# A change to a kernel

A Trainium2 kernel in raw Bass. Each change is traced through the code before it is run; then its result is given, and at the end why.

## The inputs

From the reference program:

~~~python
D_MODEL = 1024
BATCH = 1
SEQ = 1024
DEPTH = 2
N_MIXERS = 2
N_SB = (DEPTH + 1) // 2
N_MLA = DEPTH // 2
HEAD_DIM = 64
N_SB_HEADS = 12
N_MLA_HEADS = 12
MLA_Q_RANK = 768
MLA_KV_RANK = 256
MLA_NOPE = 64
MLA_ROPE = 32
MLA_QK = MLA_NOPE + MLA_ROPE
MLA_V = 64
N_MEM = 256
N_MEM_HEADS = 4
MEM_HEAD_DIM = 64
MEM_Q = N_MEM_HEADS * MEM_HEAD_DIM
MIX_WIDTH = N_SB_HEADS * HEAD_DIM + MEM_Q
SB_IN = 3 * N_SB_HEADS * HEAD_DIM + MEM_Q
MLA_IN = MLA_Q_RANK + MLA_KV_RANK + MLA_ROPE + MEM_Q
D_FF = -(-8 * D_MODEL // (3 * 256)) * 256
Q_BLOCK = 128
ROPE_THETA = 10000.0
EPS = 1e-6
kernel_name = "hybrid_stickbreak_mla_memory_swiglu"
_drawn_inputs = setup_inputs
def setup_inputs(seed: int = 0) -> dict:
    key = jax.random.key(seed)
    ks = iter(jax.random.split(key, 32))
    def w(shape, fan_in, extra=1.0):
        return jax.random.normal(next(ks), shape, jnp.float32) * (fan_in ** -0.5) * extra
    def gain(shape):
        return 1.0 + 0.05 * jax.random.normal(next(ks), shape, jnp.float32)
    res_scale = (2.0 * DEPTH) ** -0.5
    x = jax.random.normal(next(ks), (BATCH, SEQ, D_MODEL), jnp.float32)
    mem = jax.random.normal(next(ks), (BATCH, N_MEM, D_MODEL), jnp.float32)
    offset = jax.random.randint(next(ks), (BATCH, 1), 0, 1024, dtype=jnp.int32)
    positions = offset + jnp.arange(SEQ, dtype=jnp.int32)[None, :]
    return {
        "x": x,
        "mem": mem,
        "positions": positions,
        "ln_attn": gain((DEPTH, D_MODEL)),
        "w_out": w((DEPTH, MIX_WIDTH, D_MODEL), MIX_WIDTH, res_scale),
        "ln_mem": gain((DEPTH, D_MODEL)),
        "w_mem_kv": w((DEPTH, D_MODEL, 2 * MEM_Q), D_MODEL),
        "g_qn_mem": gain((DEPTH, MEM_HEAD_DIM)),
        "g_kn_mem": gain((DEPTH, MEM_HEAD_DIM)),
        "ln_ffn": gain((DEPTH, D_MODEL)),
        "w_ffn_gu": w((DEPTH, D_MODEL, 2 * D_FF), D_MODEL),
        "w_ffn_down": w((DEPTH, D_FF, D_MODEL), D_FF, res_scale),
        "sb_w_in": w((N_SB, D_MODEL, SB_IN), D_MODEL),
        "mla_w_in": w((N_MLA, D_MODEL, MLA_IN), D_MODEL),
        "mla_q_norm": gain((N_MLA, MLA_Q_RANK)),
        "mla_w_q_up": w((N_MLA, MLA_Q_RANK, N_MLA_HEADS * MLA_QK), MLA_Q_RANK),
        "mla_kv_norm": gain((N_MLA, MLA_KV_RANK)),
        "mla_w_kv_up": w((N_MLA, MLA_KV_RANK, N_MLA_HEADS * (MLA_NOPE + MLA_V)), MLA_KV_RANK),
        "mla_g_qn": gain((N_MLA, MLA_QK)),
        "mla_g_kn": gain((N_MLA, MLA_QK)),
    }
def setup_inputs(seed=0):
    import zlib
    import numpy as np
    out = dict(_drawn_inputs(seed))
    spreads = {}
    factors = {'ln_attn': 3.249,
     'ln_mem': 8.0,
     'g_qn_mem': 8.0,
     'g_kn_mem': 8.0,
     'mla_q_norm': 8.0,
     'mla_kv_norm': 8.0,
     'mla_g_qn': 8.0,
     'mla_g_kn': 8.0}
    for name, (base, spread) in spreads.items():
        noise = np.random.default_rng([zlib.crc32(name.encode()), seed]).standard_normal(out[name].shape)
        drawn = base * np.exp(spread * noise) if base else spread * noise
        out[name] = __import__('jax').numpy.asarray(drawn.astype(out[name].dtype))
    for name, factor in factors.items():
        out[name] = (out[name] * factor).astype(out[name].dtype)
    return out
~~~

## The kernel

This version passes the check below. Parts that the changes do not touch are left out, as marked.

~~~python
from contextlib import ExitStack
import concourse.bass as bass
import numpy as np
from concourse import mybir
P = 128
F32 = mybir.dt.float32
F32R = mybir.dt.float32r
I32 = mybir.dt.int32
ALU = mybir.AluOpType
ACT = mybir.ActivationFunctionType
AX = mybir.AxisListType.X
D = 1024
S = 1024
ND, NS = D // P, S // P
HALF = 512
DEPTH = 2
HD = 64
# ... lines 18 to 20 left out
QK = NOPE + ROPE
Q_RANK, KV_RANK = 768, 256
MEM, MEM_HEADS = 256, 4
MEM_Q = MEM_HEADS * HD
FF = 2816
NF = FF // P
# ... lines 27 to 30 left out
BASE = 16512
HT_AT = BASE
CONST_AT = HT_AT + 2 * ND * S * 4
WORK_AT = CONST_AT + 5 * 1024
X_AT = 229344 - NS * D * 4
class Memory:
    def __init__(self, nc, at, end):
        self.nc, self.at, self.end = nc, at, end
# ... lines 39 to 44 left out
class Phase(ExitStack):
# ... lines 46 to 48 left out
    def semaphore(self, name):
# ... lines 50 to 56 left out
def as_f32(ap):
    return ap.bitcast(F32)
def product3(pe, out, l_hi, l_lo, r_hi, r_lo, first, last):
    pe.matmul(out, l_hi, r_hi, start=first, stop=False, skip_group_check=True)
    pe.matmul(out, l_hi, r_lo, start=False, stop=False, skip_group_check=True)
    return pe.matmul(out, l_lo, r_hi, start=False, stop=last, skip_group_check=True)
def make_constants(nc, k):
    with Phase(nc) as ctx:
        made = ctx.semaphore("const_made")
# ... lines 66 to 92 left out
def project_and_swiglu(nc, tag, k, x, x_dram, x_att, a_dram, ot_dram, w_out, gain, w_gu, w_down, ht, psum, store_to):
    KB = 1024
    def place(name, at, shape, dtype=F32, base=WORK_AT, end=X_AT):
        return Memory(nc, base + int(at * KB), end)(f"{tag}_{name}", shape, dtype)
    NH = ND // 2
    NU = NF
# ... lines 99 to 108 left out
    b11, b21, b22, b12 = (place(n, at, [P, NH, HALF]) for n, at in (("b11", 0), ("b21", 8), ("b22", 28), ("b12", 74)))
    t2 = [place(f"t2_{c}", at, [P, HALF]) for c, at in enumerate((100, 102, 104.5, 82))]
# ... lines 111 to 113 left out
    s1, s2, s3, s4 = (place(f"s{n + 1}", 64 + 2 * n, [P, NH, P]) for n in range(4))
    p1, u2, u3, u4 = (place(n, at, [P, HALF]) for n, at in (("p1", 16), ("u2", 18), ("u3", 80), ("u4", 82)))
    cs = [place(f"c{q}", 72 + 2 * q, [P, HALF]) for q in range(4)]
    gate = [place(f"gate{q}", 2 * q, [P, HALF]) for q in range(4)]
    hid = place("hid", 8, [P, 2, S])
    def operand(name, at, base, end):
        return {h: place(f"{name}_{h}", at + 8 * (h == "lo"), [P, NH, HALF], F32R, base, end) for h in ("hi", "lo")}
    B11, B21, T2, T1 = (operand(n, 16 * i, HT_AT, CONST_AT) for i, n in enumerate(("B11", "B21", "T2", "T1")))
# ... lines 122 to 133 stand in the diff
    mix_bank = lambda n: n if n < 8 else n - 8
    evac_bank = lambda g, m: m % 4 if g == 0 else 2 + m % 5
    TURNS = (0, 4, 1, 5, 2, 6, 3, 7)
    def b_raw(g, c):
        return ((b11, b21), (b12, b22))[g][c // NH][:, c % NH, :]
    def stationary(n, s):
        first, second = slice(0, P), slice(P, 2 * P)
        return (raw[s][:, 0:NH, first], raw[s][:, NH:ND, first], s2[:], s1[:], s3[:], s4[:], raw[s][:, NH:ND, second])[n]
    PRODUCTS = 7
    FROM_S = {2: 2, 3: 1, 4: 3, 5: 4}
    FREED = {1: 1, 2: 2, 3: 3, 4: 5, 5: 6, 6: 7}
    C_READY = (1, 5, 6, 7)
    C_AT = (0, 3, 1, 2)
    QUARTERS = ((0, 0), (0, 1), (1, 0), (1, 1))
    LAST = NU - 1
    def hidden(q):
        fq, h = QUARTERS[q]
        return hid[:, fq, h * HALF:(h + 1) * HALF]
    with Phase(nc) as ctx:
        sem = lambda n: ctx.semaphore(f"{tag}_{n}")
        x_in = [sem(f"x_in{t}") for t in range(NS)]
        w_in, o_in = [sem(f"w_in{s}") for s in range(2)], [sem(f"o_in{s}") for s in range(3)]
        (g_in, w_hi_done, w_lo_done, o_hi_done, o_lo_done, w_used, made, mixed, squared, root, inverse, normed, turned,
         b_raw_done, b_hi, b_lo, t1_made, t2_made, t3_made, t4_made, x_out) = (
            sem(n) for n in ("g_in", "w_hi_done", "w_lo_done", "o_hi_done", "o_lo_done", "w_used", "made", "mixed",
                             "squared", "root", "inverse", "normed", "turned", "b_raw_done", "b_hi", "b_lo", "t1_made",
                             "t2_made", "t3_made", "t4_made", "x_out"))
        gu_in = [sem(f"gu_in{s}") for s in range(2)]
# ... lines 162 to 218 stand in the diff
                sp.dma_start(w_raw[c % 2][:], w_out[c * P:(c + 1) * P, :]).then_inc(w_in[c % 2], 16)
                if c >= 3:
# ... lines 221 to 231 left out
            for t in range(6, NS):
                sp.wait_ge(mixed, 2 * (t + 1))
                sp.dma_start(x_att[t * P:(t + 1) * P, :], x[:, t, :]).then_inc(x_out, 16)
# ... lines 235 to 237 left out
            load_gu(0, 1)
# ... lines 239 to 270 stand in the diff
                u = 2 * i + b
                a11, a12 = stationary(0, b), stationary(1, b)
                a21, a22 = raw[b][:, 0:NH, P:2 * P], stationary(6, b)
                pool.wait_ge(gu_in[b], 16 * (i + 1))
                for n, (out, left, right, op) in enumerate(((s1, a21, a22, ALU.add), (s2, s1[:], a11, ALU.subtract),
                                                            (s3, a11, a21, ALU.subtract), (s4, a12, s2[:], ALU.subtract))):
                    if n == 0 and not first:
                        pool.wait_ge(op_lo_done, PRODUCTS * (u - 1) + 4)
                    if n == 1:
                        pool.wait_ge(s_made, 4 * u + 1)
                    if n == 2 and not first:
                        pool.wait_ge(op_lo_done, PRODUCTS * (u - 1) + 5)
                    if n == 3:
                        pool.wait_ge(s_made, 4 * u + 2)
# ... lines 285 to 304 stand in the diff
            pool.wait_ge(w_used, 7)
            sums(0, 0, True)
            pool.wait_ge(t2_made, NH)
            for c in range(NH):
                pool.wait_ge(t1_made, c + 1)
                pool.tensor_tensor(b12[:, c, :], b22[:, c, :], b12[:, c, :], ALU.subtract).then_inc(t3_made, 1)
                pool.wait_ge(t2_made, c + 1)
# ... lines 312 to 318 stand in the diff
                u = 2 * i + b
# ... lines 320 to 323 left out
                if not first:
                    act.wait_ge(product_made, PRODUCTS * (u - 1) + n + 1)
# ... lines 326 to 337 left out
            def unit(i, b, first, last):
                following = (i, 1) if b == 0 else (i + 1, 0)
                first_product(i, b, first and b == 0)
                for n in range(PRODUCTS):
                    if not (last and b == 1):
                        upper_op(*following, n)
                    if b == 0 and n in (1, 4, 5, 6):
                        silu(i, (1, 4, 5, 6).index(n), first)
# ... lines 346 to 363 stand in the diff
                    act.wait_ge(squared, t)
                act.activation(junk[:], x[:, t, :], ACT.Square, accum_out=ss[:, t:t + 1]).then_inc(squared, 1)
            def deviations(g):
                act.wait_ge(squared, 4 * (g + 1))
                act.activation(std[:, four(g)], ss[:, four(g)], ACT.Sqrt, bias=k["eps"][:, 0:1],
                               scale=1.0 / D).then_inc(root, 1)
# ... lines 370 to 430 left out
            for n in range(PRODUCTS):
                upper_op(0, 1, n)
                if n in silu_after:
                    silu(0, silu_after.index(n), True)
            unit(0, 1, True, False)
# ... lines 436 to 442 stand in the diff
                for t in tiles:
                    dve.wait_ge(x_in[t], 16)
                    for half in range(2):
                        n, cols = 2 * t + half, slice(half * HALF, (half + 1) * HALF)
                        dve.wait_ge(made, n + 1)
                        dve.tensor_tensor(x[:, t, cols], psum[mix_bank(n)][:], x[:, t, cols], ALU.add).then_inc(mixed, 1)
# ... lines 449 to 458 left out
                dve.tensor_tensor(op["lo"][:, c, :], src, as_f32(op["hi"][:, c, :]), ALU.subtract).then_inc(b_lo, 1)
# ... lines 460 to 471 left out
            def unit(i, b, first, last, lowers=True):
                u = 2 * i + b
                following = (i, 1) if b == 0 else (i + 1, 0)
                for n in range(PRODUCTS):
# ... lines 476 to 491 left out
                    elif n == 5:
                        free(i, b, 1, first)
                        combine(cs[1], psum[5], u4, ALU.add)
                    elif n == 6:
                        free(i, b, 2, first)
                        dve.wait_ge(combined, PRODUCTS * u + 4)
# ... lines 498 to 516 stand in the diff
                                  ALU.subtract).then_inc(o_lo_done, 1)
            mix((0, 1, 2, 3))
# ... lines 519 to 544 left out
            for n in range(2, PRODUCTS):
# ... lines 546 to 558 left out
                else:
                    dve.wait_ge(combined, 4)
# ... lines 561 to 564 left out
                lower_op(0, 1, n)
            unit(0, 1, True, False)
# ... lines 567 to 590 stand in the diff
                u = 2 * i + b
                pe.wait_ge(op_lo_done, PRODUCTS * u + n + 1)
                if not first:
                    if n == 0:
                        pe.wait_ge(p1_done, u)
                    else:
                        pe.wait_ge(combined, PRODUCTS * (u - 1) + FREED[n])
                for c in range(NH):
                    if first:
                        pe.wait_ge(b_lo, 4 * n + c + 1)
                    last = product3(pe, psum[n][:], op_hi[n][:, c, :], op_lo[n][:, c, :],
                                    moving[n]["hi"][:, c, :], moving[n]["lo"][:, c, :], c == 0, c == NH - 1)
                last.then_inc(product_made, 1)
            def step(i, first, last):
# ... lines 605 to 629 stand in the diff
                pe.wait_ge(normed, 4 * (g + 1))
                if g == 0:
# ... lines 632 to 645 left out
            for wave, ns in enumerate((range(8), range(8, 12), range(12, 16))):
                for c in range(ND):
                    pe.wait_ge(w_lo_done, c + 1)
                    pe.wait_ge(o_lo_done, c + 1)
                    for n in ns:
# ... lines 651 to 653 left out
                        cols, rows = slice(half * HALF, (half + 1) * HALF), slice(t * P, (t + 1) * P)
# ... lines 655 to 668 left out
            for n in range(2, PRODUCTS):
                product(0, 0, n, True)
            for n in range(PRODUCTS):
                product(0, 1, n)
# ... lines 673 to 679 stand in the diff
                 query_scale=None):
        self.nc, self.k, self.jobs, self.causal, self.ring = nc, k, jobs, causal, ring
        self.keys_of, self.blocks_of, self.scores, self.values, self.store = keys_of, blocks_of, scores, values, store
# ... lines 683 to 694 left out
        (self.scores_made, self.raw_max, self.nmax_done, self.exp_done, self.inv_done, self.rows_done,
         self.turned, self.hi_done, self.split_done, self.pv_made, self.tmp_done, self.out_done) = (
            ctx.semaphore(f"{tag}_{n}") for n in (
                "scores_made", "raw_max", "nmax_done", "exp_done", "inv_done", "rows_done", "turned",
                "hi_done", "split_done", "pv_made", "tmp_done", "out_done"))
        self.stored = [ctx.semaphore(f"{tag}_stored{s}") for s in range(2)]
        self.ns, self.nj = 4 * len(jobs), len(jobs)
        self.first = [sum(blocks_of(half) for _, half in jobs[:n]) for n in range(len(jobs) + 1)]
# ... lines 703 to 706 left out
        steps, made, exps, inverses, rows = [], 0, 0, 0, 0
# ... lines 708 to 754 left out
        step = ("V",) + self.of(tau)
# ... lines 756 to 876 left out
    def sync(self, sp, turn=0):
        for n, (h, half) in enumerate(self.jobs):
            sp.wait_ge(self.out_done, 1 + turn * self.nj + n + 1)
            sp.dma_start(self.store(h, half, turn), self.o_out[n % 2][:]).then_inc(self.stored[n % 2], 16)
    def finish(self, sp, turns=1):
# ... lines 882 to 887 left out
def memory_heads(nc, tag, k, x, x_dram, ln, mem_dram, ln_mem, w_kv, g_q, g_k, w_q, ht, psum, ot_dram, ahead):
    KB = 1024
    def place(name, at, shape, dtype=F32):
        return Memory(nc, WORK_AT + at * KB, X_AT)(f"{tag}_{name}", shape, dtype)
    NM = MEM // P
    NKH, NQH = NM * MEM_HEADS, NS * MEM_HEADS
    QG = NQH // 2
# ... lines 895 to 921 left out
        sem = lambda n: ctx.semaphore(f"{tag}_{n}")
# ... lines 923 to 1062 left out
                    dve.scalar_tensor_tensor(ht["lo"][:, c, group(g)], psum[n % 4][:], gcol[:, c:c + 1],
                                             as_f32(ht["hi"][:, c, group(g)]), ALU.mult, ALU.subtract).then_inc(lo_done, 1)
# ... lines 1065 to 1093 left out
                dve.scalar_tensor_tensor(mt["lo"][:, c, :], psum[c % 4][:, 0:MEM], mcol[:, c:c + 1],
                                         as_f32(mt["hi"][:, c, :]), ALU.mult, ALU.subtract).then_inc(m_lo, 1)
# ... lines 1096 to 1197 left out
        at = Attend(nc, ctx, f"{tag}a", mem, psum, k, jobs, lambda tile: MEM, lambda half: MEM // P, False, scores,
                    lambda h, j: v[:, j, h, :],
                    lambda h, half, turn: ot_dram[SB_Q + h * HD:SB_Q + (h + 1) * HD, half * HALF:(half + 1) * HALF],
                    mem, 4, psum["pair"], plan=[8]+[min(32,8+2*(t+1)) for t in range(16)], extras=ahead.extras)
# ... lines 1202 to 1224 left out
        self.raw, self.hi, self.lo, self.sources, self.extras = raw, hi, lo, sources, extras
# ... lines 1226 to 1259 left out
    rows = w_in_dram.rearrange("(c p) n -> p c n", p=P)
# ... lines 1261 to 1263 left out
    out_bank, bank = psum[6], psum[7]
# ... lines 1265 to 1267 left out
    NC = len(chained)
# ... lines 1269 to 1281 left out
        sem = lambda n: ctx.semaphore(f"{tag}_{n}")
# ... lines 1283 to 1290 left out
        stored = [sem(f"stored{s}") for s in range(2)]
# ... lines 1292 to 1311 left out
            def store(g):
                for n, c in enumerate((1, 0)):
                    sp.wait_ge(out_done, 2 * g + n + 1)
                    row = g * P if c else (g + 1) * P - P
                    sp.dma_start(ot_dram[bass.ds(row, P), c * HALF:(c + 1) * HALF], o_out[n][:]).then_inc(stored[n], 16)
# ... lines 1317 to 1338 left out
            def step(t, g, last):
                if t < NB:
                    f = first_col[t]
                    pool.wait_ge(run_hi_done, NB * g + t + 1)
                    wait(pool, sums_made, g, NB, t - NR + 3)
                    pool.tensor_tensor(run_lo[t % NR][:, f:HALF], run[t % NR][:, f:HALF],
                                       as_f32(run_hi[t % NR][:, f:HALF]), ALU.subtract).then_inc(run_split, 1)
                if not last:
                    for i, c in LOWER.get(t, ()):
                        lower(i, c, g + 2)
# ... lines 1349 to 1382 left out
            def step(t, g, last):
                if t < NB:
                    f, s = first_col[t], soft[t % NA]
                    act.wait_ge(abs_done, NB * g + t + 1)
                    act.activation(s[:, f:HALF], s[:, f:HALF], ACT.Exp, scale=-1.0).then_inc(exp_done, 1)
                if exists(t + 1, g, last):
                    magnitude(t + 1, g)
                if t < NB:
                    act.wait_ge(exp_done, NB * g + t + 1)
                    act.activation(s[:, f:HALF], s[:, f:HALF], ACT.Ln, bias=1.0).then_inc(soft_done, 1)
                b = t - LAG_U
                if exists(b, g, last):
                    f = first_col[b % NB]
                    act.wait_ge(sums_made, NB * g + b + 1)
                    wait(act, pv_made, g, NB, b - NW + 1)
                    act.activation(wt[b % NW][:, f:HALF], psum[b % NZ][:, f:HALF], ACT.Exp).then_inc(weight_done, 1)
                beside(t, g, last)
# ... lines 1400 to 1468 left out
            def step(t, g, last):
                if t < NB:
                    f, r = first_col[t], run[t % NR]
                    dve.wait_ge(soft_done, NB * g + t + 1)
                    wait(dve, run_split, g, NB, t - NR + 1)
                    dve.scalar_tensor_tensor(r[:, f:HALF], psum[t % NZ][:, f:HALF], 0.0,
                                             soft[t % NA][:, f:HALF], ALU.max, ALU.add).then_inc(sp_done, 1)
                b = t - 1
                if exists(b, g, last):
                    f, r = first_col[b % NB], run[b % NR]
                    if b % NB in chained:
                        dve.wait_ge(run_added, NC * g + n_chained[b % NB] - (NC if b < 0 else 0))
                    else:
                        dve.wait_ge(sp_done, NB * g + b + 1)
                    wait(dve, sums_made, g, NB, b - NR + 3)
                    dve.tensor_copy(run_hi[b % NR][:, f:HALF], r[:, f:HALF]).then_inc(run_hi_done, 1)
                if t in chained:
                    fn, r = first_col[t - 2], run[t % NR]
                    dve.wait_ge(sp_done, NB * g + t + 1)
                    dve.tensor_tensor(r[:, fn:HALF], r[:, fn:HALF], run[(t - 2) % NR][:, fn:HALF],
                                      ALU.add).then_inc(run_added, 1)
                b = t - LAG_PV + 0
                if b % NB in END and exists(b, g, last):
                    n = END[b % NB]
                    dve.wait_ge(pv_made, NB * g + b + 1)
                    wait(dve, stored[n], g, 16, -16 if b < 0 else 0)
                    dve.tensor_copy(o_out[n][:], out_bank[:]).then_inc(out_done, 1)
                beside(t, g, last)
# ... lines 1497 to 1603 left out
def latent_inputs(nc, tag, k, w_dram, q_gain, kv_gain, positions, g_q, g_k, ht, cq, ckv, table, k_rot, k_ss, at, psum, wk):
    H = ROPE // 2
    NQ, NK, KVW = Q_RANK // P, KV_RANK // P, KV_RANK + ROPE
    PW = Q_RANK // 2
# ... lines 1608 to 1622 left out
    rows = w_dram.rearrange("(c p) n -> c p n", p=P)
# ... lines 1624 to 1626 left out
        sem = lambda n: ctx.semaphore(f"{tag}_{n}")
# ... lines 1628 to 1685 left out
                    dve.scalar_tensor_tensor(dst["lo"][:, c, cols], psum[6 + n % 2][:], gcol[:, col:col + 1],
                                             as_f32(dst["hi"][:, c, cols]), ALU.mult, ALU.subtract).then_inc(lo_done, 1)
# ... lines 1688 to 1820 left out
def latent_heads(nc, tag, k, w_q_up, w_kv_up, g_k, cq, ckv, table, k_rot, k_ss, at, psum, ot_dram):
# ... lines 1822 to 1824 left out
    G, HT, H = NS * 2, NS // 2, ROPE // 2
# ... lines 1826 to 1860 left out
    with Phase(nc) as ctx:
# ... lines 1862 to 1873 left out
        sem = lambda n: ctx.semaphore(f"{tag}_{n}")
# ... lines 1875 to 1883 left out
        bank = psum[7]
# ... lines 1885 to 1936 left out
                pool.tensor_tensor(wk["lo"][:], wk_raw[:], as_f32(wk["hi"][:]), ALU.subtract).then_inc(wk_lo, 1)
# ... lines 1938 to 1959 left out
                pool.tensor_tensor(qt["lo"][:, h, columns(half)], q32[:, h, columns(half)], as_f32(qt["hi"][:, h, columns(half)]), ALU.subtract).then_inc(q_split, 1)
            def step(what, g):
                kind, n = what.split()[0], what.split()[-1]
                if kind == "ksq":
                    square_keys(int(n), g)
                elif kind == "krot":
                    rotate_keys(int(n), g)
                elif kind == "qlo":
                    lower_scaled(int(n), g)
                elif kind == "wq":
                    lower_queries(int(n), g + 1)
                elif kind == "wk":
                    lower_keys(g + 1)
                elif kind == "v0":
                    lower_values(0, 2 * g)
                elif kind == "v1":
                    lower_values(1, 2 * g - 1)
# ... lines 1977 to 2124 left out
                    dve.scalar_tensor_tensor(kt["lo"][:, h, cols], bank_of(what, g)[:], gcol[:, 0:1],
                                             as_f32(kt["hi"][:, h, cols]), ALU.mult, ALU.subtract).then_inc(k_split, 1)
# ... lines 2127 to 2137 left out
        def _(pe):
# ... lines 2139 to 2161 left out
            def prepare(pe, what, g):
                kind, n = what.split()[0], what.split()[1:]
                if kind == "kv":
# ... lines 2165 to 2168 left out
                    for i in range(2):
                        out, rows = bank_of(what, g)[:, i * 2 * P:(i + 1) * 2 * P], slice((2 * u + i) * P, (2 * u + i + 1) * P)
# ... lines 2171 to 2174 left out
                elif kind == "q":
                    u, part = int(n[0]), int(n[1])
# ... lines 2177 to 2225 left out
def build(nc, a, out):
    with ExitStack() as ctx:
        banks = ctx.enter_context(nc.psum_tensor("banks", [P, 8, HALF], F32))
        psum = {b: banks[:, b, :] for b in range(8)}
        psum["pair"] = [banks[:, 2 * i:2 * i + 2, :].rearrange("p a b -> p (a b)") for i in range(2)]
# ... lines 2231 to 2237 stand in the diff
        k["eps"] = mem("eps", [P, 1])
# ... lines 2239 to 2297 left out
~~~

## The check

Each version is built for the chip and then run in the instruction-level simulator with its race detector on. The run must end, and the outputs must be finite and agree with the reference within bounds. A version can fail by a data race, a semaphore race, a deadlock, NaN or inf, wrong values, a read of memory that it has not written, or a refusal by the build. The simulator fills memory that was never written with NaN and refuses most reads of bytes that still belong to an earlier tile.

## Change 1, to the kernel above

~~~diff
--- before.py
+++ after.py
@@ -122,12 +122,21 @@
     T3 = operand("T3", 84, WORK_AT, X_AT)
     B22, T4 = (operand(n, 16 * i, X_AT, X_AT + 32 * KB) for i, n in enumerate(("B22", "T4")))
     moving = [B11, B21, T2, T1, T3, B22, T4]
-    a_raw = [place(f"a_raw{e}", 18 * e, [P, HALF], F32, HT_AT, CONST_AT) for e in range(2)]
-    dn_raw = [place(f"dn_raw{e}", 18 * e + 2, [P, D], F32, HT_AT, CONST_AT) for e in range(2)]
-    a_hi, a_lo = ([place(f"a_{h}{e}", 18 * e + at, [P, HALF], F32R, HT_AT, CONST_AT) for e in range(2)]
-                  for h, at in (("hi", 6), ("lo", 8)))
-    dn_hi, dn_lo = ([place(f"dn_{h}{e}", 18 * e + at, [P, D], F32R, HT_AT, CONST_AT) for e in range(2)]
-                    for h, at in (("hi", 10), ("lo", 14)))
+    NC = NU // 2
+    LEFT = ("a11", "a12", "a22", "s1", "s2", "s3", "s4")
+    DOWN = (("a11", "b11"), ("a12", "b21"), ("s4", "b22"), ("s1", "t1"), ("s2", "t2"), ("s3", "t3"), ("a22", "t4"))
+    HELD_AT = {"b11": "b11", "b21": "b21", "b22": "b22", "b12": "b12", "t1": "b11", "t2": "b11", "t3": "b22", "t4": "b11"}
+    NDOWN, RING = NC * len(DOWN), 4
+    mixed_hid = {n: place(f"mixed_{n}", at, [P, HALF]) for n, at in (("s1", 100), ("s2", 102), ("s4", 104.5))}
+    a_raw = [place(f"a_raw{r}", 20 + 2 * r, [P, HALF]) for r in range(RING)]
+    A_AT, W_AT = (64, 68, 44, 48), (28, 32, 36, 40)
+    a_hi, a_lo = ([place(f"a_{h}{r}", A_AT[r] + at, [P, HALF], F32R) for r in range(RING)] for h, at in (("hi", 0), ("lo", 2)))
+    wd_hi, wd_lo = ([place(f"wd_{h}{r}", W_AT[r] + at, [P, HALF], F32R) for r in range(RING)] for h, at in (("hi", 0), ("lo", 2)))
+    in_ht = lambda n, i, slot: place(f"{n}_{i}", 2 * slot, [P, HALF], F32, HT_AT, CONST_AT)
+    held = {"b11": [in_ht("d11", i, i) for i in range(NC)], "b21": [in_ht("d21", i, NC + i) for i in range(NC)],
+            "b22": [in_ht("d22", i, 2 * NC + i) for i in range(NC - 1)] + [place("d22_10", 94, [P, HALF])],
+            "b12": [place(f"d12_{i}", 52 + 2 * i if i < 6 else 84 + 2 * (i - 6), [P, HALF]) for i in range(NC)]}
+    d1 = [place(f"d1_{m}", at, [P, HALF]) for m, at in enumerate((96, 98, 16, 18))]
     gu_rows = w_gu.rearrange("(c p) f -> p c f", p=P)
     outs = [(t, n) for t in range(NS) for n in range(D // HALF)]
     four = lambda g: slice(4 * g, 4 * g + 4)
@@ -162,57 +171,95 @@
         s_made, op_hi_done, op_lo_done, product_made, p1_done, combined, silu_done, hid_done = (
             sem(n) for n in ("s_made", "op_hi_done", "op_lo_done", "product_made", "p1_done", "combined", "silu_done",
                              "hid_done"))
-        hid_out = [sem(f"hid_out{fq}") for fq in range(2)]
-        a_in, dn_in, x_back = [sem(f"a_in{e}") for e in range(2)], [sem(f"dn_in{e}") for e in range(2)], sem("x_back")
-        a_hi_done, a_lo_done, dn_hi_done, dn_lo_done, dn_used, dn_made, added, stored = (
-            sem(n) for n in ("a_hi_done", "a_lo_done", "dn_hi_done", "dn_lo_done", "dn_used", "dn_made", "added", "stored"))
+        left_out = {n: sem(f"left_out_{n}") for n in LEFT}
+        a_in, x_back = [sem(f"a_in{r}") for r in range(RING)], sem("x_back")
+        d_in = {n: [sem(f"{n}_in{r}") for r in range(RING)] for n in ("b11", "b21", "b22", "b12")}
+        sheared, a_hi_done, a_lo_done, wd_hi_done, wd_lo_done, dn_used, dn_made, d1_done, added, stored = (
+            sem(n) for n in ("sheared", "a_hi_done", "a_lo_done", "wd_hi_done", "wd_lo_done", "dn_used", "dn_made", "d1_done",
+                             "added", "stored"))
+        summed = {n: sem(f"{n}_summed") for n in ("t1", "t2", "t3", "t4")}
         block = ctx.enter_context(nc.Block())
         def pairs(eng, step):
             step(0, True, False)
             with eng.Fori(1, NU // 2 - 1) as i:
                 step(i, False, False)
             step(NU // 2 - 1, False, True)
-        def down_chunks(eng, step):
-            for h in range(2):
-                for e in range(2):
-                    step(h, 0, e)
-                with eng.Fori(1, NF // 2 - 1) as i:
-                    for e in range(2):
-                        step(h, i, e)
-                for e in range(2):
-                    step(h, NF // 2 - 1, e)
-        def opens(i):
-            return isinstance(i, int) and i == 0
-        def closes(i):
-            return isinstance(i, int) and i == NF // 2 - 1
+        quarter = lambda r, c: (slice(4 * r, 4 * r + 4), slice(c * HALF, (c + 1) * HALF))
+        ADDS = ((("x", 0, 0),), (("x", 0, 0),), (("x", 0, 1),), (("x", 0, 1), ("x", 1, 1)), (("u",), ("ux", 0, 1)),
+                (("u",), ("ux", 1, 0), ("ux", 1, 1)), (("x-", 1, 0),))
+        order_of_adds = [(p, m, n) for p, ops in enumerate(ADDS) for m in range(4) for n in range(len(ops))]
+        nth_add = {key: n + 1 for n, key in enumerate(order_of_adds)}
+        last_read = lambda p, m: nth_add[p, m, max(n for n, op in enumerate(ADDS[p]) if op[0] != "ux")]
+        def before(p, m, n):
+            what = ADDS[p][n]
+            if what[0] == "ux":
+                return nth_add[p, m, 0]
+            same = [nth_add[q, m, i] for q, ops in enumerate(ADDS[:p]) for i, op in enumerate(ops)
+                    if op[1:] == what[1:] and (what[0] == "u") == (op[0] == "u")]
+            return max(same, default=0)
+        def wait_used(eng, g):
+            p, i = divmod(g, NC)
+            if i == NC - 1:
+                eng.wait_ge(dn_made, 4 * (p + 1))
+            else:
+                eng.wait_ge(dn_used, (NC - 1) * p + i + 1)
         @block.sync
         def _(sp):
             def load_gu(i, b):
                 sp.dma_start(raw[b][:], gu_rows[:, :, bass.ds(i * 2 * P + b * FF, 2 * P)]).then_inc(gu_in[b], 16)
+            def keep(name, i):
+                src = mixed_hid[name][:] if name in mixed_hid else hidden({"a11": 0, "a12": 2, "a22": 3, "s3": 1}[name])
+                sp.dma_start(a_dram[bass.ds(i * P + LEFT.index(name) * NC * P, P), :], src).then_inc(left_out[name], 16)
+            def keep_plain(i, n):
+                sp.wait_ge(hid_done, 4 * i + (1, 2, 4)[n])
+                keep(("a11", "a22", "a12")[n], i)
+            def keep_sheared(i, n):
+                sp.wait_ge(sheared, 4 * i + n + 1)
+                keep(("s1", "s3", "s2", "s4")[n], i)
             def step(i, first, last):
                 if not last:
-                    for b in range(2):
-                        sp.wait_ge(op_lo_done, PRODUCTS * (2 * i + b + 1))
-                        load_gu(i + 1, b)
-                for fq, n in enumerate((3, 4)):
-                    sp.wait_ge(hid_done, 4 * i + n)
-                    sp.dma_start(a_dram[bass.ds((2 * i + fq) * P, P), :], hid[:, fq, :]).then_inc(hid_out[fq], 16)
-            def load_down(h, i, e):
-                n = NF * h + 2 * i + e
-                if h or not opens(i):
-                    sp.wait_ge(a_lo_done, n - 1)
-                    sp.wait_ge(dn_lo_done, n - 1)
-                else:
-                    sp.wait_ge(product_made, PRODUCTS * LAST + 2 + e)
-                if closes(i) and h == 0 and e == 0:
-                    for fq in range(2):
-                        sp.wait_ge(hid_out[fq], 16 * (NU // 2))
-                sp.dma_start(a_raw[e][:], a_dram[bass.ds((2 * i + e) * P, P), h * HALF:(h + 1) * HALF]).then_inc(a_in[e], 16)
-                sp.dma_start(dn_raw[e][:], w_down[bass.ds((2 * i + e) * P, P), :]).then_inc(dn_in[e], 16)
-            def store(h):
-                for t in range(4 * h, 4 * h + 4):
-                    sp.wait_ge(added, 2 * (t + 1))
-                    sp.dma_start(store_to[t * P:(t + 1) * P, :], x[:, t, :]).then_inc(stored, 16)
+                    sp.wait_ge(op_lo_done, PRODUCTS * (2 * i + 1))
+                    load_gu(i + 1, 0)
+                if not first:
+                    for n in range(4):
+                        keep_sheared(i - 1, n)
+                if not last:
+                    sp.wait_ge(op_lo_done, PRODUCTS * (2 * i + 2))
+                    load_gu(i + 1, 1)
+                    for n in range(3):
+                        keep_plain(i, n)
+            def load_left(g):
+                p, i = divmod(g, NC)
+                name = DOWN[p][0]
+                if g >= RING:
+                    sp.wait_ge(a_lo_done, g - RING + 1)
+                sp.wait_ge(left_out[name], 16 * (i + 1) + (16 if name in ("s1", "s2", "s3", "s4") else 0))
+                sp.dma_start(a_raw[g % RING][:], a_dram[(LEFT.index(name) * NC + i) * P:(LEFT.index(name) * NC + i + 1) * P, :]
+                             ).then_inc(a_in[g % RING], 16)
+            def load_right(name, i):
+                r, c = int(name[1]) - 1, int(name[2]) - 1
+                sp.dma_start(held[name][i][:], w_down[(2 * i + r) * P:(2 * i + r + 1) * P, c * HALF:(c + 1) * HALF]
+                             ).then_inc(d_in[name][i % RING], 16)
+            def load_down(g):
+                p, i = divmod(g, NC)
+                load_left(g)
+                if p < 3:
+                    if g >= RING:
+                        sp.wait_ge(wd_hi_done, g - RING + 1)
+                    load_right(DOWN[p][1], i)
+                if p in (1, 2) and (g - NC) % 2 == 0:
+                    j = (g - NC) // 2
+                    if j >= RING:
+                        sp.wait_ge(summed["t1"], j - RING + 1)
+                    load_right("b12", j)
+            def store(r, c, p, n):
+                rows, cols = quarter(r, c)
+                for m in range(4):
+                    t = 4 * r + m
+                    sp.wait_ge(added, nth_add[p, m, n])
+                    sp.dma_start(store_to[t * P:(t + 1) * P, cols], x[:, t, cols]).then_inc(stored, 16)
+            for name in ("s1", "s2", "s3", "s4"):
+                sp.sem_inc(left_out[name], 16)
             for c in range(ND):
                 if c >= 2:
                     sp.wait_ge(w_lo_done, c - 1)
@@ -239,32 +286,29 @@
             step(0, True, False)
             with sp.Fori(1, NU // 2 - 1) as i:
                 step(i, False, False)
-            for fq in range(2):
-                sp.wait_ge(hid_out[fq], 16 * (NU // 2 - 1))
-            for e in range(2):
-                load_down(0, 0, e)
-            step(NU // 2 - 1, False, True)
+            step(NC - 1, False, True)
+            sp.wait_ge(op_lo_done, PRODUCTS * (LAST + 1))
+            sp.wait_ge(product_made, PRODUCTS * LAST + 2)
+            for g in range(RING):
+                load_down(g)
             sp.wait_ge(product_made, PRODUCTS * (LAST + 1))
-            for t in range(NS):
-                sp.dma_start(x[:, t, :], x_att[t * P:(t + 1) * P, :]).then_inc(x_back, 16)
-            with sp.Fori(1, NF // 2 - 1) as i:
-                for e in range(2):
-                    load_down(0, i, e)
-            for e in range(2):
-                load_down(0, NF // 2 - 1, e)
-            for e in range(2):
-                load_down(1, 0, e)
-            with sp.Fori(1, 4) as i:
-                for e in range(2):
-                    load_down(1, i, e)
-            store(0)
-            with sp.Fori(4, NF // 2 - 1) as i:
-                for e in range(2):
-                    load_down(1, i, e)
-            for e in range(2):
-                load_down(1, NF // 2 - 1, e)
-            store(1)
-            sp.wait_ge(stored, 16 * NS)
+            for g in range(RING, NDOWN):
+                if g == 6:
+                    keep_plain(NC - 1, 0)
+                if g in (8, 10):
+                    keep_plain(NC - 1, g // 2 - 3)
+                if g in (13, 15, 17, 19):
+                    keep_sheared(NC - 1, (g - 13) // 2)
+                load_down(g)
+                if 5 <= g < 5 + NS:
+                    sp.dma_start(x[:, g - 5, :], x_att[(g - 5) * P:(g - 4) * P, :]).then_inc(x_back, 16)
+                if g == 3 * NC + 2:
+                    store(0, 0, 1, 0)
+                if g == 6 * NC:
+                    store(0, 1, 4, 1)
+            store(1, 1, 5, 2)
+            store(1, 0, 6, 0)
+            sp.wait_ge(stored, 16 * 4 * 4)
         @block.gpsimd
         def _(pool):
             def sums(i, b, first):
@@ -285,20 +329,41 @@
                         if not first:
                             pool.wait_ge(op_lo_done, PRODUCTS * (u - 1) + 6)
                     pool.tensor_tensor(out[:], left, right, op).then_inc(s_made, 1)
+            def shear(i, n, first):
+                a11, a21, a12, a22 = (hidden(q)[:] for q in range(4))
+                name, out, left, right, op = (("s1", mixed_hid["s1"][:], a21, a22, ALU.add),
+                                              ("s3", a21, a11, a21, ALU.subtract),
+                                              ("s2", mixed_hid["s2"][:], mixed_hid["s1"][:], a11, ALU.subtract),
+                                              ("s4", mixed_hid["s4"][:], a12, mixed_hid["s2"][:], ALU.subtract))[n]
+                if n == 0:
+                    pool.wait_ge(hid_done, 4 * i + 4)
+                if n >= 2:
+                    pool.wait_ge(sheared, 4 * i + (1, 3)[n - 2])
+                if name in mixed_hid:
+                    pool.wait_ge(left_out[name], 16 * i + 16)
+                pool.tensor_tensor(out, left, right, op).then_inc(sheared, 1)
+            def hide(i, n, first):
+                q = C_AT[n]
+                pool.wait_ge(combined, PRODUCTS * (2 * i + 1) + C_READY[n])
+                pool.wait_ge(silu_done, 4 * i + n + 1)
+                if not first:
+                    name = ("a11", "s3", "a12", "a22")[q]
+                    pool.wait_ge(left_out[name], 16 * i + (16 if name == "s3" else 0))
+                pool.tensor_tensor(hidden(q), cs[q][:], gate[q][:], ALU.mult).then_inc(hid_done, 1)
             def step(i, first, last):
                 sums(i, 1, False)
+                if not first:
+                    for n in range(4):
+                        shear(i - 1, n, first)
                 if not last:
                     sums(i + 1, 0, False)
-                for n, q in enumerate(C_AT):
-                    pool.wait_ge(combined, PRODUCTS * (2 * i + 1) + C_READY[n])
-                    pool.wait_ge(silu_done, 4 * i + n + 1)
-                    if not first:
-                        pool.wait_ge(hid_out[QUARTERS[q][0]], 16 * i)
-                    pool.tensor_tensor(hidden(q), cs[q][:], gate[q][:], ALU.mult).then_inc(hid_done, 1)
-            def lower_down(h, i, e):
-                n = NF * h + 2 * i + e
-                pool.wait_ge(dn_hi_done, n + 1)
-                pool.tensor_tensor(dn_lo[e][:], dn_raw[e][:], as_f32(dn_hi[e][:]), ALU.subtract).then_inc(dn_lo_done, 1)
+                    for n in range(4):
+                        hide(i, n, first)
+            def lower_right(g):
+                p, i = divmod(g, NC)
+                pool.wait_ge(wd_hi_done, g + 1)
+                pool.tensor_tensor(wd_lo[g % RING][:], held[HELD_AT[DOWN[p][1]]][i][:], as_f32(wd_hi[g % RING][:]),
+                                   ALU.subtract).then_inc(wd_lo_done, 1)
             for c in range(ND):
                 pool.wait_ge(w_hi_done, c + 1)
                 pool.tensor_tensor(w_lo[c][:], w_raw[c % 2][:], as_f32(w_hi[c][:]), ALU.subtract).then_inc(w_lo_done, 1)
@@ -312,7 +377,15 @@
                 pool.wait_ge(b_lo, 8)
                 pool.tensor_tensor(b21[:, c, :], t2[c][:], b21[:, c, :], ALU.subtract).then_inc(t4_made, 1)
             pairs(pool, step)
-            down_chunks(pool, lower_down)
+            lower_right(0)
+            for n in range(4):
+                lower_right(n + 1)
+                hide(NC - 1, n, False)
+            for n in range(4):
+                lower_right(n + 5)
+                shear(NC - 1, n, False)
+            for g in range(9, NDOWN):
+                lower_right(g)
         @block.scalar
         def _(act):
             def upper_op(i, b, n, first=False):
@@ -346,18 +419,27 @@
             def step(i, first, last):
                 for b in range(2):
                     unit(i, b, first, last)
-            def upper_down(h, i, e):
-                n = NF * h + 2 * i + e
-                act.wait_ge(a_in[e], 16 * (NF // 2 * h + i + 1))
-                if h and opens(i) and e:
-                    act.wait_ge(dn_made, 8)
-                elif h and not opens(i):
-                    act.wait_ge(dn_used, n - 2)
-                elif h or not opens(i):
-                    act.wait_ge(dn_used, n - 1)
-                act.activation(a_hi[e][:], a_raw[e][:], ACT.Copy).then_inc(a_hi_done, 1)
-                act.wait_ge(dn_in[e], 16 * (NF // 2 * h + i + 1))
-                act.activation(dn_hi[e][:], dn_raw[e][:], ACT.Copy).then_inc(dn_hi_done, 1)
+            def upper_down(g):
+                p, i = divmod(g, NC)
+                name = DOWN[p][1]
+                act.wait_ge(a_in[g % RING], 16 * (g // RING + 1))
+                if g >= RING:
+                    wait_used(act, g - RING)
+                elif g == 0:
+                    act.wait_ge(op_lo_done, PRODUCTS * (LAST + 1))
+                elif g == 2:
+                    act.wait_ge(product_made, PRODUCTS * LAST + 4)
+                act.activation(a_hi[g % RING][:], a_raw[g % RING][:], ACT.Copy).then_inc(a_hi_done, 1)
+                if p < 3:
+                    act.wait_ge(d_in[name][i % RING], 16 * (i // RING + 1))
+                else:
+                    act.wait_ge(summed[name], i + 1)
+                act.activation(wd_hi[g % RING][:], held[HELD_AT[name]][i][:], ACT.Copy).then_inc(wd_hi_done, 1)
+            def keep_first(m):
+                act.wait_ge(dn_made, m + 1)
+                if m == 0:
+                    act.wait_ge(combined, PRODUCTS * (LAST + 1))
+                act.activation(d1[m][:], psum[m][:], ACT.Copy).then_inc(d1_done, 1)
             def squares(t):
                 act.wait_ge(mixed, 2 * (t + 1))
                 if t:
@@ -436,7 +518,10 @@
             with act.Fori(1, NU // 2 - 1) as i:
                 step(i, False, False)
             step(NU // 2 - 1, False, True)
-            down_chunks(act, upper_down)
+            for g in range(NDOWN):
+                upper_down(g)
+                if NC + RING <= g < NC + RING + 4:
+                    keep_first(g - NC - RING)
         @block.vector
         def _(dve):
             def mix(tiles):
@@ -498,19 +583,50 @@
                         combine(cs[2], u3, psum[6], ALU.subtract)
                     if not (last and b == 1):
                         lower_op(*following, n)
+                    elif n == 5:
+                        lower_left(0)
+                        lower_left(1)
             def step(i, first, last):
                 for b in range(2):
                     unit(i, b, first, last)
-            def lower_down(h, i, e):
-                n = NF * h + 2 * i + e
-                dve.wait_ge(a_hi_done, n + 1)
-                dve.tensor_tensor(a_lo[e][:], a_raw[e][:], as_f32(a_hi[e][:]), ALU.subtract).then_inc(a_lo_done, 1)
-            def add(h, banks):
-                for n in banks:
-                    t, half = 4 * h + n // 2, n % 2
-                    cols = slice(half * HALF, (half + 1) * HALF)
-                    dve.wait_ge(dn_made, 8 * h + n + 1)
-                    dve.tensor_tensor(x[:, t, cols], psum[n][:], x[:, t, cols], ALU.add).then_inc(added, 1)
+            def lower_left(g):
+                dve.wait_ge(a_hi_done, g + 1)
+                dve.tensor_tensor(a_lo[g % RING][:], a_raw[g % RING][:], as_f32(a_hi[g % RING][:]),
+                                  ALU.subtract).then_inc(a_lo_done, 1)
+            def total(name, i):
+                b11, b21, b22, b12 = (held[n][i][:] for n in ("b11", "b21", "b22", "b12"))
+                if name == "t1":
+                    dve.wait_ge(d_in["b12"][i % RING], 16 * (i // RING + 1))
+                    dve.wait_ge(wd_lo_done, i + 1)
+                    dve.tensor_tensor(b11, b12, b11, ALU.subtract).then_inc(summed["t1"], 1)
+                elif name == "t2":
+                    dve.wait_ge(wd_lo_done, 3 * NC + i + 1)
+                    dve.tensor_tensor(b11, b22, b11, ALU.subtract).then_inc(summed["t2"], 1)
+                elif name == "t3":
+                    dve.tensor_tensor(b22, b22, b12, ALU.subtract).then_inc(summed["t3"], 1)
+                else:
+                    dve.wait_ge(wd_lo_done, 4 * NC + i + 1)
+                    dve.tensor_tensor(b11, b11, b21, ALU.subtract).then_inc(summed["t4"], 1)
+            def add(p, m):
+                bank = psum[4 * (p % 2) + m]
+                dve.wait_ge(dn_made, 4 * p + m + 1)
+                for n, what in enumerate(ADDS[p]):
+                    if before(p, m, n):
+                        dve.wait_ge(added, before(p, m, n))
+                    if what[0] == "u":
+                        if p == 4:
+                            dve.wait_ge(d1_done, m + 1)
+                        ins = dve.tensor_tensor(d1[m][:], bank[:], d1[m][:], ALU.add)
+                    else:
+                        rows, cols = quarter(*what[1:])
+                        part = x[:, rows.start + m, cols]
+                        if what[0] == "x":
+                            ins = dve.tensor_tensor(part, bank[:], part, ALU.add)
+                        elif what[0] == "ux":
+                            ins = dve.tensor_tensor(part, part, d1[m][:], ALU.add)
+                        else:
+                            ins = dve.tensor_tensor(part, part, bank[:], ALU.subtract)
+                    ins.then_inc(added, 1)
             for c in range(ND):
                 dve.wait_ge(o_hi_done, c + 1)
                 dve.tensor_tensor(ot["lo"][:, c, :], o_raw[c % 3][:], as_f32(ot["hi"][:, c, :]),
@@ -567,24 +683,19 @@
             with dve.Fori(1, NU // 2 - 1) as i:
                 step(i, False, False)
             step(NU // 2 - 1, False, True)
-            for e in range(2):
-                lower_down(0, 0, e)
-            with dve.Fori(1, NF // 2 - 1) as i:
-                for e in range(2):
-                    lower_down(0, i, e)
-            for e in range(2):
-                lower_down(0, NF // 2 - 1, e)
-            lower_down(1, 0, 0)
-            dve.wait_ge(x_back, 16 * NS)
-            add(0, range(6))
-            lower_down(1, 0, 1)
-            add(0, (6, 7))
-            with dve.Fori(1, NF // 2 - 1) as i:
-                for e in range(2):
-                    lower_down(1, i, e)
-            for e in range(2):
-                lower_down(1, NF // 2 - 1, e)
-            add(1, range(8))
+            for g in range(NDOWN):
+                p, i = divmod(g, NC)
+                if g >= 2:
+                    lower_left(g)
+                if p and RING <= i < RING + 4:
+                    if g == NC + RING:
+                        dve.wait_ge(x_back, 16 * NS)
+                    add(p - 1, i - RING)
+                for name, at, by in (("t1", 17, 2), ("t2", 35, 1), ("t3", 38, 1), ("t4", 46, 1)):
+                    if at <= g < at + by * NC and (g - at) % by == 0:
+                        total(name, (g - at) // by)
+            for m in range(4):
+                add(len(DOWN) - 1, m)
         @block.tensor
         def _(pe):
             def product(i, b, n, first=False):
@@ -605,25 +716,27 @@
                 for b in range(2):
                     for n in range(PRODUCTS):
                         product(i, b, n)
-            def down(h, i, e):
-                n = NF * h + 2 * i + e
-                pe.wait_ge(a_lo_done, n + 1)
-                pe.wait_ge(dn_lo_done, n + 1)
-                for m in range(8):
-                    t, half = m // 2, m % 2
-                    if opens(i) and e == 0:
-                        if h:
-                            pe.wait_ge(added, m + 1)
-                        elif m == 0:
-                            pe.wait_ge(p1_done, NU)
-                        elif m < 7:
-                            pe.wait_ge(combined, PRODUCTS * LAST + FREED[m])
-                    cols, rows = slice(half * HALF, (half + 1) * HALF), slice(t * P, (t + 1) * P)
-                    last = product3(pe, psum[m][:], a_hi[e][:, rows], a_lo[e][:, rows], dn_hi[e][:, cols],
-                                    dn_lo[e][:, cols], opens(i) and e == 0, closes(i) and e == 1)
-                    if closes(i) and e == 1:
+            def down(g):
+                p, i = divmod(g, NC)
+                pe.wait_ge(a_lo_done, g + 1)
+                pe.wait_ge(wd_lo_done, g + 1)
+                for m in range(4):
+                    if i == 0 and p >= 2:
+                        pe.wait_ge(added, last_read(p - 2, m))
+                        if p == 2:
+                            pe.wait_ge(d1_done, m + 1)
+                    elif g == 0 and m == 0:
+                        pe.wait_ge(p1_done, NU)
+                    elif g == 0:
+                        pe.wait_ge(combined, PRODUCTS * LAST + FREED[m])
+                    elif g == NC and m < 3:
+                        pe.wait_ge(combined, PRODUCTS * LAST + FREED[4 + m])
+                    rows, r = slice(m * P, (m + 1) * P), g % RING
+                    last = product3(pe, psum[4 * (p % 2) + m][:], a_hi[r][:, rows], a_lo[r][:, rows], wd_hi[r][:], wd_lo[r][:],
+                                    i == 0, i == NC - 1)
+                    if i == NC - 1:
                         last.then_inc(dn_made, 1)
-                if not (closes(i) and e == 1):
+                if i < NC - 1:
                     last.then_inc(dn_used, 1)
             def turn(g, m):
                 c = m if g == 0 else TURNS[m]
@@ -673,7 +786,8 @@
             with pe.Fori(1, NU // 2 - 1) as i:
                 step(i, False, False)
             step(NU // 2 - 1, False, True)
-            down_chunks(pe, down)
+            for g in range(NDOWN):
+                down(g)
 class Attend:
     def __init__(self, nc, ctx, tag, mem, psum, k, jobs, keys_of, blocks_of, causal, scores, values, store,
                  rows_mem, ring, score_banks, out_banks=(6, 7), plan=None, extras={}, lag=1, wrap=False, low_mem=None,
@@ -2231,7 +2345,7 @@
         x_mid = nc.dram_tensor("x_mid", (S, D), F32, kind="Internal").ap()
         ot_dram = nc.dram_tensor("attention_out_t", (D, S), F32, kind="Internal").ap()
         x_att = nc.dram_tensor("x_att", (S, D), F32, kind="Internal").ap()
-        a_dram = nc.dram_tensor("hidden_rows", (FF, S), F32, kind="Internal").ap()
+        a_dram = nc.dram_tensor("hidden_rows", (7 * FF // 2, HALF), F32, kind="Internal").ap()
         k, mem = {}, Memory(nc, CONST_AT, WORK_AT)
         for n, dt in (("ident", F32), ("ident_r", F32R), ("strict", F32R), ("causal", F32R), ("upper", F32R), ("lower", F32R)):
             k[n] = mem(n, [P, P], dt)
~~~

### Trace

1. Hunks in order.
 - Buffers: a_raw ring of 4 at 20–28 KB; a_hi/a_lo at 64, 68, 44, 48; wd_hi/wd_lo at 28–44; held d11, d21, d22 in the ht space; d12, d22_10 and d1 in the work space; mixed_hid at 100, 102, 104.5.
 - Semaphores: left_out (7), a_in (4), d_in (16), summed, sheared, d1_done; ADDS, nth_add, before, last_read, wait_used.
 - SP: keep_plain, keep_sheared, load_down for 77 g, four quarter stores.
 - Pool: shear, hide, lower_right. ACT: upper_down, keep_first. DVE: lower_left, total, add. PE: down on banks 4*(p%2)+m.
 - a_dram becomes (9856, 512).

2. Space. WORK_AT = 16512+65536+5120 = 87168 and X_AT = 229344-32768 = 196576, so 109408 bytes, 106.84 KB. The highest tile, s4 at 104.5, ends at 106.5 KB, 352 bytes short of the end. The ht slots: d11 0–10, d21 11–21, d22 22–31, and 32 slots of 2 KB are exactly 64 KB. a_dram holds 7*11*128 = 9856 rows, which is 7*2816//2. All fit.

3. Are reused bytes still being read? The first four loads follow `product_made, PRODUCTS * LAST + 2` and the full op_lo_done. d11_0..3 lie in the first 8 KB of B11, read by product 0, which is finished. s1–s4 at 64–72 KB are finished by op_lo_done. d12 (52 up, 84 up) and x come after `product_made, PRODUCTS * (LAST + 1)`. d1 at 16/18 covers p1 and u2, and keep_first(0) waits for all of combined. a_hi[2] at 44 and wd_hi[2] at 36 wait for product_made +4; the places of raw and the op tiles are in left-out lines, so that overlap cannot be read directly.

4. Does the keep traffic run in order? Trip 0: hide(0) writes hid, keep_plain(0) stores a11, a22, a12 after hid_done 1, 2, 4; C_AT=(0,3,1,2) makes those quarters 0, 3, 2. Middle trip i=5: Pool does sums(5,1), shear(4), sums(6,0), hide(5). hide(5) waits left_out a11 ≥ 80, five keeps, and s3 ≥ 96, the seed plus five. SP reaches keep_sheared(4) in step 5 before that. Last trip i=10: shear(9), then hide(10) and shear(10) sit between lower_right calls. hid_done 41 for g=6 needs lower_right(1) only; g=10 needs hid_done 44, hence lower_right(4), hence dn_used 1, hence loads already issued. a11 of i=10 is loaded at g=10, a12 at g=21, s4 at g=32, after keeps at g=6, 10 and 19. No cycle appears.

5. The seeds. `sp.sem_inc(left_out[name], 16)` makes four DMA semaphores 16 before their first DMA. The Trainium skill's page on DMA: Bandwidth & Descriptors says that a DMA's semaphore must be 0 at first DMA use. The counts themselves stay consistent: shear(0) waits 16, the load of row 0 waits 32, and each following keep of a name is issued only after the previous one has landed. This leaves a mild doubt about the rule, not about the order.

6. DVE inside the last unit: lower_left(0) and (1) at n==5 wait for a_hi_done 1 and 2. ACT's upper_down(0), (1) need only a_in, d_in and op_lo_done; SP's loads need product 1 of the last unit, already past at n==5. DVE does not block itself.

7. Ring reuse. g=4: SP waits a_lo_done 1 and wd_hi_done 1; ACT waits dn_used 1. g=15: wait_used(11), p=1, i=1-1=0, so dn_used 11. At i=10, dn_made 4(p+1) stands in for dn_used. d_in is per name and per slot, and the earlier transfer of a slot has been consumed through wd_hi_done, or t1 for b12. Each wait has one possible set of increments.

8. The algebra. P1=a11·b11, P2=a12·b21, P3=s4·b22, P5=s1·t1, P6=s2·t2, P7=s3·t3, P4=a22·t4. x00 gets P1+P2; x01 gets P3+P5+U2; x11 gets P5+U3; x10 gets U3-P4, with d1 starting as P1. t1=b12-b11, t2=b22-t1, t3=b22-b12, t4=t2-b21: Winograd's form. total("t2", 0) at g=35 waits wd_lo_done 34, so t1 has been split; t3 rewrites b22 at g=38, after t2 read it; t4 at 46 waits 45. Values hold. The adds of one x part or of d1 are chained by `before`, which covers the same-engine read after write.

9. PSUM, bank by bank. PE takes 0–3 at p=0 after p1_done and FREED, 4–6 at g=11 after FREED[4..6]. At p=2 it waits for `last_read(0, m)` and d1_done m+1, two separate readers of bank m. Are those two ordered against each other? ACT: `act.wait_ge(dn_made, m + 1)` then `act.activation(d1[m][:], psum[m][:], ACT.Copy)`. DVE: `dve.wait_ge(dn_made, 4 * p + m + 1)` with p=0, then `tensor_tensor(part, bank[:], part, ...)`. Both read bank m on all 128 partitions, behind the same dn_made value. d1_done is waited by DVE only `if p == 4`; keep_first never waits for added.

10. Does the surrounding order separate them? At g=15 ACT issues a_hi(15), wd_hi(15), keep_first(0). DVE waits a_hi_done 16, runs lower_left(15), then, after x_back, add(0, 0). Both streams leave the same a_hi(15) and then each does one 512-column operation before the bank-0 read. dn_made 1 is long satisfied, since ACT at g=15 waited for PE's g=11. So the reads start close together. lower_left(16) orders add(0,1) behind keep_first(0), but for equal m nothing intervenes, and m=1, 2, 3 repeat the pattern at g=16, 17, 18.

11. Is a read against a read a fault? The Trainium skill's PSUM page says that a ScalarE read and a VectorE read of one bank and quadrant at the same time raise PSUM_COLLISION and mostly return wrong data; the hardware neither arbitrates nor stalls. Disjoint or equal bytes make no difference. So the pair is a true bank conflict, four times over.

12. Remaining: last_read for p=4 and 5 names the u add, the only PSUM reader there; stores wait for the final add of each quarter part, and 16 stores total 256, equal to 16*4*4. These close.

13. Weighing: space, ring, algebra and queue order hold. The one unordered access found is keep_first(m) against add(0, m) on banks 0–3, met first near g=15. The seeded DMA semaphores are a lesser doubt. The forecast is a PSUM bank conflict; the chance of a pass rests on the detector not counting two reads.

Verdict before the run: it fails with a data race (chance of passing: 41 in 100).

### Result

The version failed with a data race.

~~~text
PsumBankConflict: PSUM bank conflict (core 0): DVE READ(banks) and the earlier Activation READ(banks) both use PSUM bank 0, partitions 0-31, and nothing orders them: the earlier instruction is Activation instruction #1064 and engine DVE is only synchronized with Activation instructions through #1062.
Prior Instruction I-6853 : ACT Activation wait:S[l0f_combined]>=154 out=[dt.float32@l0f_d1_0_5365_set:[[512, 128], [1, 512]]] in=[dt.float32@banks_set:[[4096, 128], [1, 512]], 0, 1, 0] func=ActivationFunctionType.Copy  update:S[l0f_d1_done]++1
Current Instruction I-7636 : DVE TensorTensor wait:S[l0f_dn_made]>=1 out=[dt.float32@x_117_set:[[8192, 128], [1, 512]]] in=[dt.float32@banks_set:[[4096, 128], [1, 512]], dt.float32@x_117_set:[[8192, 128], [1, 512]]] op=AluOpType.add  update:S[l0f_added]++1
~~~

## Trying a fix

Steps 9 to 11 found it: I-6853 is `keep_first(0)` reading bank 0 into d1_0, I-7636 is `add(0, 0)` behind `dn_made` 1; DVE has synchronized through Activation #1062, not #1064. `add(0, m)` needs `d1_done` m+1 for all four m, an existing count.

~~~diff
--- before.py
+++ after.py
@@ -611,4 +611,6 @@
                 bank = psum[4 * (p % 2) + m]
                 dve.wait_ge(dn_made, 4 * p + m + 1)
+                if p == 0:
+                    dve.wait_ge(d1_done, m + 1)
                 for n, what in enumerate(ADDS[p]):
                     if before(p, m, n):
~~~

Each DVE read of banks 0 to 3 in pass 0 now follows the ACT copy of the same bank. The new risk is a deadlock: at g=15+m `keep_first(m)` needs only pass-0 products, the last `combined` and operands lowered up to g=15+m, all of which DVE has issued before `add(0, m)`. Later passes have one PSUM reader each. A second fault in the later totals or stores, not reached by the failed run, remains the chief doubt. Chance of passing: 85 in 100.

The patched version passed the check.

The run confirms that the wait on `d1_done` cures the conflict on banks 0 to 3 without deadlock; the patched version was not run on a chip. Each pass-0 add can no longer overlap the copy of its own bank, and the `p == 4` wait is redundant. "needs only pass-0 products" is false: `upper_down(15 + m)` first waits for product g=11+m, in pass 1, and for its own loads. The Vector engine has issued `lower_left(11 + m)` before `add(0, m)` as well, so the added wait closes no cycle there.

## Why change 1 failed

The Trainium skill's PSUM page makes overlapping ScalarE and VectorE reads of one bank and quadrant a `PSUM_COLLISION`, so two readers need an order between themselves. Before the change the down projection had one reader of its banks, the Vector engine's `add`; `upper_down` read only `a_raw` and `dn_raw`. `keep_first` brought in the second. A chip would be exposed too (not run).

The trace in hindsight. The forecast was right. Steps 9 to 11 decided it, and they hold. Step 3 leaves the places of the raw and operand tiles to left-out lines, and step 6 leans on a partly unprinted `unit`. The checker does count two reads, which settles the doubt in step 13. The seeded `left_out` semaphores of step 5 stand unchanged in the patched version; the simulator accepts them, but under the skill page's rule that a DMA semaphore be 0 at first use they stay unsettled for the chip (not run).

To carry over. When a change gives a PSUM bank and quadrant a second reader on another engine, look for an order between the two readers themselves, by a direct wait or through a chain of other waits. A shared wait on the matmul does not order them.
